# A change to a kernel

A Trainium2 kernel in Tile. Each change is traced through the code before it is run; then its result is given, and at the end why.

## The inputs

From the reference program:

~~~python
D_MODEL = 1024
BATCH = 1
SEQ = 1024
DEPTH = 2
GRID_W = 64
CTX_LEN = 256
D_FF = 4 * D_MODEL
EPS = 1e-6
N_EVEN = (DEPTH + 1) // 2
N_ODD = DEPTH // 2
MLSTM_HEADS = 6
MLSTM_DH = 128
D_A = MLSTM_HEADS * MLSTM_DH
D_B = D_MODEL - D_A
FNET_GROUPS = 4
FNET_GC = D_B // FNET_GROUPS
MLSTM_CHUNK = 64
QK_CONV_W = 3
EVEN_IN = 4 * D_A + 4 * MLSTM_HEADS + D_B
DIFF_HEADS = 6
DIFF_DH = 64
DIFF_DV = 2 * DIFF_DH
D_C = DIFF_HEADS * DIFF_DV
D_D = D_MODEL - D_C
CONV_W = 31
ODD_IN = 3 * D_C + 2 * D_D
Q_BLOCK = 128
ROPE_BASE = 10000.0
kernel_name = "hybrid_mlstm_fnet_diffattn_conformer_dit"
_first_inputs = setup_inputs
_narrow_inputs = setup_inputs
~~~

The reference program's inputs, by name, type and shape:

~~~text
x: float32 [1, 1024, 1024]
c: float32 [1, 1024]
ctx: float32 [1, 256, 1024]
c_ctx: float32 [1024]
w_mod: float32 [2, 1024, 6144]
b_mod: float32 [2, 6144]
g_norm: float32 [2, 2, 1024]
w_in_even: float32 [1, 1024, 3352]
b_gate: float32 [1, 24]
w_qk_conv: float32 [1, 3, 1536]
g_mlstm_head: float32 [1, 768]
w_out_even: float32 [1, 1024, 1024]
w_in_odd: float32 [1, 1024, 2816]
lam_p: float32 [1, 4, 64]
g_subln: float32 [1, 128]
w_dw: float32 [1, 31, 256]
g_conv_ln: float32 [1, 256]
b_conv_ln: float32 [1, 256]
w_out_odd: float32 [1, 1024, 1024]
w_ff1: float32 [2, 1024, 4096]
w_ff2: float32 [2, 4096, 1024]
g_final: float32 [1024]
~~~

## The kernel

This version passes the check below. Parts that the changes do not touch are left out, as marked.

~~~python
import math
from contextlib import ExitStack, nullcontext
import numpy as np
import concourse.bass as bass
from concourse import mybir
from concourse.masks import make_identity
F32 = mybir.dt.float32
F32R = mybir.dt.float32r
AF = mybir.ActivationFunctionType
ALU = mybir.AluOpType
PSUM = bass.MemoryType.PSUM
DRAM = bass.MemoryType.DRAM
ADD, SUB, MUL, MAX, MIN = ALU.add, ALU.subtract, ALU.mult, ALU.max, ALU.min
P = 128
D = 1024
KT = D // P
T_LAT, T_CTX = 1024, 256
NTOK = T_LAT + T_CTX
NCH = NTOK // P
EPS = 1e-6
TBS = [(0, 512), (512, 512), (1024, 256)]
HB = 3
OUT1 = (6, 7, 0, 1, 2, 3, 4, 5)
# ... lines 24 to 29 stand in the diff
def body(tc, A, out):
    with ExitStack() as es:
        trunk(tc, es, A, out)
def flat(t):
    return t.rearrange("p a b c -> p (a b c)")
def trunk(tc, es, A, out):
    nc = tc.nc
    act, dve, pool, pe, sp = nc.scalar, nc.vector, nc.gpsimd, nc.tensor, nc.sync
    cst = es.enter_context(tc.tile_pool(name="cst", bufs=1))
    wp = es.enter_context(tc.tile_pool(name="wp", bufs=1))
    ap_ = es.enter_context(tc.tile_pool(name="acts", bufs=1))
    psa = es.enter_context(tc.tile_pool(name="psa", bufs=3, space=PSUM))
    psb_stack = es.enter_context(ExitStack())
    cur = {"psb": psb_stack.enter_context(tc.tile_pool(name="psb", bufs=4, space=PSUM))}
    dram = es.enter_context(tc.tile_pool(name="dram", bufs=1, space=DRAM))
    def f(ap):
        return ap.bitcast(F32)
    ident = cst.tile([P, P], F32, name="ident")
    make_identity(nc, ident)
    ones = cst.tile([P, P], F32, name="ones")
    nc.any.memset(ones, 1.0)
    oneD = cst.tile([P, 1], F32, name="oneD")
    nc.any.memset(oneD, 1.0 / D)
    vec = cst.tile([P, NVEC], F32, name="vec")
    sp.dma_start(vec, A["vec"])
    def col(i):
        return vec[:, i:i + 1]
    def acc(w=512):
        t = psa.tile([P, 512], F32, tag="acc", name="acc")
        return t[:, :w]
    def aux(name="aux"):
        return cur["psb"].tile([P, 512], F32, tag="aux", name=name)
    def lone():
        return cur["psb"].tile([P, 512], F32, tag="lone", bufs=1, name="lone")
    def wstage(src, shape):
        st = wp.tile([P, 1024], F32, tag="st", bufs=3, name="st")
        n = int(np.prod(shape))
        v = st[:, :n]
        if len(shape) == 2:
            v = v.rearrange("p (a b) -> p a b", b=shape[1])
        sp.dma_start(v, src)
        return v
    nsplit = [0]
    def wsplit(v, shape, pl=None, tag="wa", bufs=3):
        pl = pl or wp
        n = int(np.prod(shape))
        hi = pl.tile([P, 1024], F32R, tag=tag + "h", bufs=bufs, name=tag + "h")[:, :n]
        lo = pl.tile([P, 1024], F32R, tag=tag + "l", bufs=bufs, name=tag + "l")[:, :n]
        if len(shape) == 2:
            hi = hi.rearrange("p (a b) -> p a b", b=shape[1])
            lo = lo.rearrange("p (a b) -> p a b", b=shape[1])
        act.copy(hi, v)
        dve.tensor_sub(lo, v, f(hi))
        return hi, lo
    def wload(src, shape, pl=None, tag="wa", bufs=3):
        return wsplit(wstage(src, shape), shape, pl, tag, bufs)
    def actpair(tb, pl=None, pre="a", bufs=(32, 8)):
        pl = pl or ap_
        if tb == 2:
            t = pl.tile([P, 512], F32R, tag=pre + "2", bufs=bufs[1], name=pre + "2")
            return t[:, :256], t[:, 256:]
        t = pre + "5"
        hi = pl.tile([P, 512], F32R, tag=t, bufs=bufs[0], name=t)
        lo = pl.tile([P, 512], F32R, tag=t, bufs=bufs[0], name=t)
        return hi, lo
    def mm3(ps, lhs, rhs, first, last):
        (lh, ll), (rh, rl) = lhs, rhs
        pe.matmul(ps, lh, rh, start=first, stop=False)
        pe.matmul(ps, lh, rl, start=False, stop=False)
        pe.matmul(ps, ll, rh, start=False, stop=last)
    def strm(tb):
        return 1 if tb == 2 else 0
    def proj(ps, w, h, order=range(KT)):
# ... lines 103 to 113 left out
    def mod_half(l, ch, h, st_fn, bank):
        ps = bank()
        for k in range(KT):
            v = st_fn(A["w_mod"][l, k, :, ch, h * 512:(h + 1) * 512]).rearrange("p (t j i) -> p t j i", j=4, i=32)
# ... lines 118 to 128 left out
    def mod_steps_dve(l, ch, ns, load, nk):
        b0 = V_BM + (l * 6 + ch) * 8
        for q in range(4):
            sc = cst.tile([P, 512], F32, tag="dg", name="sc")
            av = [cst.tile([P, 256], F32, tag="mt", name="av"), sc[:, 0:256]]
            for k0 in range(0, KT, nk):
                w = load(A["w_mod"][l, k0:k0 + nk, :, ch, q * 256:(q + 1) * 256].rearrange("k p c -> p k c"), (nk, 256))
                for k in range(k0, k0 + nk):
# ... lines 137 to 141 left out
                    yield
# ... lines 143 to 152 left out
            yield
# ... lines 154 to 158 left out
    def sq_acc(tmp, x, k, tot):
        w = x.shape[-1]
        if k == 0:
            act.activation(tot[:, :w], x, AF.Square)
        else:
            s = tmp()
            act.activation(s[:, :w], x, AF.Square)
# ... lines 166 to 168 left out
    def rstd_steps(tot, w, scale_col, aux=aux):
# ... lines 170 to 180 left out
        yield
        pe.matmul(pr[:, :w], ones, dg[:, :n, :], start=True, stop=True)
        yield pr
    def rstd_of(*a):
        *_, pr = rstd_steps(*a)
        return pr
    later = []
    def norm_later(tot, w, bank, sink):
        def steps():
            yield 3
            st = rstd_steps(tot, w, oneD, bank)
            next(st)
            yield 5
            sink(next(st))
        g = steps()
        later.append([next(g), g])
    def passed(us):
        for e in list(later):
            e[0] -= us
            if e[0] <= 0:
                e[0] = next(e[1], None)
                if e[0] is None:
                    later.remove(e)
    def drain():
        while later:
            passed(100)
    def norm_apply(tmp, x, r, l, n, k, s, tb):
        w = x.shape[-1]
# ... lines 209 to 211 left out
        hi, lo = actpair(tb)
        act.activation(hi, t, AF.Identity, bias=b)
        dve.scalar_tensor_tensor(lo, t, b, f(hi), ADD, SUB)
        return hi, lo
    hT = {}
    eg = ExitStack()
    pf4 = eg.enter_context(tc.tile_pool(name="four", bufs=1, side="right", reuse_waits="tile"))
    bg = pf4.tile([P, 24], F32, name="bg")
    sp.dma_start(bg, A["b_gate"].partition_broadcast(P))
    with tc.tile_pool(name="start", bufs=1) as p0, tc.tile_pool(name="startw", bufs=1) as p0w:
        xs = {(k, tb): p0.tile([P, TBS[tb][1]], F32, name=f"x{k}_{tb}") for tb in (0, 1, 2) for k in range(KT)}
        def tmp():
            return p0.tile([P, 512], F32, tag="tmp", bufs=8, name="tmp")
        def st0(src):
            t = p0w.tile([P, 512], F32, tag="wm", bufs=8, name="wm")
            sp.dma_start(t, src)
            return t
        def load_xs(tb):
            o, w = TBS[tb]
            for k in range(KT):
                sp.dma_start(xs[k, tb], A["xT"][:, k, o:o + w])
# ... lines 233 to 243 left out
        for h in (0, 1):
            mod_half(0, 1, h, st0, aux)
            for a, b in ((0, 3), (3, 6), (6, 8))[2 * h:2 * h + 2]:
                wgf.append(wload(A["w_gf"][:, a:b, :], (b - a, 280)))
# ... lines 248 to 250 left out
        for tb in (1, 2):
            load_xs(tb)
        for tb in (1, 2):
            apply0(tb, rstd0(tb), range(KT))
    rb = dram.tile([3, NCH, 2, 2, 2, P], F32, name="rb")
    dc = dram.tile([12, NCH], F32, name="dc")
    hraw = dram.tile([6, P, NTOK], F32, name="hraw")
    og = dram.tile([6, P, NTOK], F32, name="og")
    yf = dram.tile([2, P, NTOK], F32, name="yf")
# ... lines 260 to 266 left out
        tb, off = (c // 4, c % 4 * P) if c < 8 else (2, (c - 8) * P)
        return tb, off
    QS = P ** -0.5
    with ExitStack() as em, eg:
# ... lines 271 to 274 left out
        sp.dma_start(chd, A["chd"])
# ... lines 276 to 278 left out
        for c, ks in [(c, (0, 1, 2, 3)) for c in range(3)] + [(c, (4, 5, 6, 7)) for c in range(3)] + \
                [(c, range(KT)) for c in range(3, NCH)]:
            tb, off = tok(c)
            if c not in gps:
                gps[c] = acc(280)
            ps = gps[c]
            for k in ks:
                w = wgf[k // 3]
                mm3(ps, tuple(t[:, off:off + P] for t in hT[k, tb]), (w[0][:, k % 3, :], w[1][:, k % 3, :]),
# ... lines 288 to 290 left out
            with tc.high_priority():
                dve.tensor_add(G[:, c, :], ps[:, 0:24], bg)
                act.copy(fh[:, c, :], ps[:, 24:280])
# ... lines 294 to 365 left out
        def to_rb(kind, t):
            for d in range(2):
                for g in range(3):
                    a = 32 * d + 2 * g
                    sp.dma_start(rb[g, :, kind, d].rearrange("c h t -> h c t"), ch(t)[a:a + 2])
        for d in range(2):
            sp.dma_start(dc[6 * d:6 * d + 6, :], dcy[32 * d:32 * d + 6, :])
        sp.dma_start(decb, dc.partition_broadcast(P))
# ... lines 374 to 384 left out
        def qk_tile(dst, h, hh, wcol):
            w = wload(A["w_qk0"][wcol], (KT, P))
# ... lines 387 to 389 left out
            for tb, (o, n) in enumerate(TBS):
                ps = acc(n)
                proj(ps, w, [hT[k, tb] for k in range(KT)])
                b = 1 + o if tb < 2 else 3 + o
                act.copy(u[:, b:b + n], ps)
# ... lines 395 to 414 left out
        zl = [aux("zl") for _ in range(4)]
        for k in range(8):
            th_, tl_ = wload(A["tabl"][k], (1024,))
# ... lines 418 to 421 left out
        def chan(zs, W, o0):
            n = W // 2
            for m in range(2):
                z0, y1 = (pm.tile([P, 512], F32, tag="ct", bufs=2, name="ct") for _ in range(2))
                z1, y0 = (pm.tile([P, 512], F32, tag="cy", bufs=2, name="cy") for _ in range(2))
                act.copy(z0[:, 0:n], zs[m][0])
                act.copy(z1[:, 0:n], zs[m][1])
# ... lines 429 to 432 left out
                act.copy(z0[:, 0:n], pp[:, :n])
# ... lines 434 to 437 left out
                sp.dma_start(yf[m, :, o0:o0 + n], y0[:, :n])
                sp.dma_start(yf[m, :, o0 + n:o0 + W], y1[:, :n])
        chan([zl[0:2], zl[2:4]], T_LAT, 0)
        th_, tl_ = wload(A["tabc"], (2, 256))
        zc = [aux("zc") for _ in range(2)]
# ... lines 443 to 449 left out
        def v_proj0(g):
            v = {}
            wv = [wload(A["w_v0"][g][:, a:a + 4, :], (4, 256)) for a in (0, 4)]
            for c in (9, 8, 7, 6, 5, 4, 3, 2, 1, 0):
                tb, off = tok(c)
                ps = acc(256)
                for kk in range(KT):
                    w = wv[kk // 4]
                    mm3(ps, tuple(t[:, off:off + P] for t in hT[kk, tb]),
# ... lines 459 to 461 left out
                act.copy(v[c][:, :, 0:P], ps.rearrange("p (h d) -> p h d", d=P))
# ... lines 463 to 465 left out
        def stm(src, shape):
            t = pb.tile([P, 1, 256], F32, tag="stm", bufs=3, name="stm")
            sp.dma_start(t, src)
            return t
        def all_mods():
            for l, c in ((0, 2), (0, 4), (0, 3), (0, 5)):
                yield from mod_steps_dve(l, c, 2, stm, 1)
        mods = all_mods()
        def mods_on(n):
            with tc.high_priority(offset=-400):
                for _ in range(n):
                    next(mods, None)
        def st_update(g, c, d, k, v, old):
# ... lines 479 to 490 left out
            if old is None:
                act.copy(new, pv3(pu))
# ... lines 493 to 498 left out
        def mlstm(g, q, k, v):
            order_b = (9, 8, 7, 6, 5, 4, 3, 2, 1, 0)
            order_f = (8, 9, 0, 1, 2, 3, 4, 5, 6, 7)
            cb, st = {}, None
            for c in order_b:
                cb[c] = st
                if c != 0:
                    st = st_update(g, c, 1, k, v, st)
                    mods_on(2)
            cf = None
            for c in order_f:
                tb, off = tok(c)
                bc = pb.tile([P, 2, 2, 2, P], F32, tag="bc", bufs=2, name="bc")
                sp.dma_start(bc, rb[g, c].partition_broadcast(P))
# ... lines 513 to 527 left out
                for d in range(2):
# ... lines 529 to 539 left out
                    pn.append(ps)
# ... lines 541 to 550 left out
                for hh in range(2):
# ... lines 552 to 554 left out
                    act.activation(jk, ht[:, hh, :], AF.Square, accum_out=ss[:, hh:hh + 1])
# ... lines 556 to 566 left out
                sp.dma_start(hraw[2 * g:2 * g + 2, :, c * P:(c + 1) * P].rearrange("h p t -> p h t"), ho)
        def o_tile(w, h, tb):
            o, n = TBS[tb]
            ps = acc(n)
# ... lines 571 to 583 left out
        for h in range(3):
            w = wload(A["w_o0"][h], (KT, P))
            for tb in (0, 1, 2):
                o_tile(w, h, tb)
        wo = [wload(A["w_o0"][h], (KT, P)) for h in (3, 4, 5)]
        for tb in (0, 1, 2):
            for h in (3, 4, 5):
                o_tile(wo[h - 3], h, tb)
    class Res:
        def __init__(self, l, tmp):
            self.l, self.tmp, self.x, self.tot, self.bank = l, tmp, {}, {}, lone
        def update(self, ps, ch, fo, tb, norm, seg=None):
# ... lines 596 to 598 left out
            with tc.high_priority():
                dve.scalar_tensor_tensor(xt, ps, mod[:, self.l, ch, fo, s:s + 1], xt, MUL, ADD)
            if norm:
# ... lines 602 to 604 left out
                with tc.high_priority() if seg else nullcontext():
                    sq_acc(self.tmp, xt, fo, self.tot[key])
        def out_mm(self, w, cat, fo, tb, order):
            ps = acc(TBS[tb][1])
            proj(ps, w, [cat[k, tb] for k in range(KT)], order)
            self.update(ps, 2, fo, tb, True)
            passed(TBS[tb][1] / 100)
        def norm2(self, tb, h2):
# ... lines 613 to 615 left out
            norm_later(self.tot[tb], TBS[tb][1], self.bank, sink)
    def mlp(res, pf, pw, p2, tbs, h2, segs, finish, pre, lead, side):
        l = res.l
        nh = A["ff1"].shape[1]
        first = nh % HB or HB
        blocks = [list(range(first))] + [list(range(b, b + HB)) for b in range(first, nh, HB)]
        def load(hd, w1, w2):
            if hd not in w1:
                w1[hd] = wload(A["ff1"][l, hd], (KT, P))
            if hd not in w2:
                w2[hd] = wload(A["ff2"][l, hd], (1024,), pw, "wb")
        def up(w1, tb):
            n = TBS[tb][1]
            ps = acc(n)
            proj(ps, w1, [h2[k, tb] for k in range(KT)])
            r = pf.tile([P, 512], F32, tag="s5", bufs=13, name="s5")[:, :n]
            act.activation(r, ps, AF.Relu)
            act.activation(r, r, AF.Square)
            hi, lo = actpair(tb, p2 if tb == 2 else pf, "s", (13, 3))
            act.copy(hi, r)
            dve.tensor_sub(lo, r, f(hi))
            passed(n / 100)
            return hi, lo
        def down(blk, w2, s, fo, seg, norm):
            tb, a, n = seg
            ps = aux("ff2")[:, :n]
            for j, hd in enumerate(blk):
                mm3(ps, tuple(t[:, fo * P:(fo + 1) * P] for t in w2[hd]), tuple(t[:, a:a + n] for t in s[hd, tb]),
                    j == 0, j == len(blk) - 1)
            res.update(ps, 5, fo, tb, norm, seg if norm else None)
            passed(len(blk) * n / 800)
        def ups(blk, w1, w2, s, tb):
            for hd in blk:
                load(hd, w1, w2)
                s[hd, tb] = up(w1[hd], tb)
        torder = list(dict.fromkeys(g[0] for g in segs))
        w1, w2, s = {}, {}, {}
        for i, tb in enumerate(torder):
            for bi, blk in enumerate(blocks[:lead]):
                if lead > 1:
# ... lines 656 to 658 left out
                ups(blk, w1, w2, s, tb)
                if bi == 0 and i + 1 < len(torder) and pre:
                    pre[torder[i + 1]]()
                for fo in range(KT):
                    down(blk, w2, s, fo, (tb, 0, TBS[tb][1]), False)
        for blk in blocks[lead:-1]:
            w1, w2, s = {}, {}, {}
            for hd in blk:
                load(hd, w1, w2)
                for tb in tbs:
                    s[hd, tb] = up(w1[hd], tb)
            for fo in range(KT):
                for _ in range(3):
                    next(side, None)
                for tb in tbs:
                    down(blk, w2, s, fo, (tb, 0, TBS[tb][1]), False)
        for _ in side:
            pass
        blk = blocks[-1]
        w1, w2, s = {}, {}, {}
        two = len(torder) == 2
        ups(blk, w1, w2, s, torder[0])
        for i, tb in enumerate(torder):
            if i + 1 < len(torder):
                ups(blk[:1] if two else blk, w1, w2, s, torder[i + 1])
            elif two:
                ups(blk[1:], w1, w2, s, tb)
            for seg in segs:
                if seg[0] == tb:
                    for fo in range(KT):
                        down(blk, w2, s, fo, seg, True)
                    norm_later(res.tot[seg], seg[2], acc if two and seg == segs[-1] else lone,
                               lambda r, seg=seg: finish(seg, r))
        drain()
    def split_act(t, tb):
        hi, lo = actpair(tb)
        act.copy(hi, t)
        dve.tensor_sub(lo, t, f(hi))
        return hi, lo
    xd = dram.tile([P, KT, T_LAT], F32, name="xd")
    h1 = {}
    with ExitStack() as ef:
        pfw, pfx, pf, pfy = (ef.enter_context(tc.tile_pool(name=n, bufs=1, reuse_waits="tile"))
                             for n in ("ffw0", "ffx0", "ff0", "ffy0"))
        def tmp():
            return pf.tile([P, 512], F32, tag="s5", bufs=13, name="s5")
        def cat0(k, tb):
            o, w = TBS[tb]
            a = tmp()[:, :w]
            if k < 6:
                b = tmp()[:, :w]
                sp.dma_start(a, hraw[k, :, o:o + w])
                sp.dma_start(b, og[k, :, o:o + w])
                dve.scalar_tensor_tensor(a, b, 1.0, a, ADD, MUL)
            else:
                sp.dma_start(a, yf[k - 6, :, o:o + w])
# ... lines 715 to 718 left out
        ws = [wload(A["w_out0"][fo], (KT, P)) for fo in range(2)]
        for tb in (0, 1, 2):
            for k in order:
                cat[k, tb] = cat0(k, tb)
        for tb in (0, 1, 2):
# ... lines 724 to 727 left out
        for fo in range(5):
            w = ws[fo] if fo < 2 else wload(A["w_out0"][fo], (KT, P))
            for tb in (0, 1, 2):
                o, n = TBS[tb]
                for k in range(fo * 2, min(8, fo * 2 + 2)):
                    sp.dma_start(res.x[k, tb], A["xT"][:, k, o:o + n])
                res.out_mm(w, cat, fo, tb, order)
        wl = [wload(A["w_out0"][fo], (KT, P), pfw, "wb") for fo in range(5, 8)]
        h2 = {}
        for tb in (0, 2, 1):
# ... lines 738 to 740 left out
        def fin0(seg, r):
            tb, o, w = seg[0], *TBS[seg[0]]
            for k in range(KT):
                if tb < 2:
                    sp.dma_start(xd[:, k, o:o + w], res.x[k, tb])
                h1[k, tb] = norm_apply(tmp, res.x[k, tb], r, 1, 0, k, strm(tb), tb)
        def mods1():
            for c in (1, 0, 2, 4, 3, 5):
                yield from mod_steps_dve(1, c, 2 if c < 2 else 1, wstage, 4)
            mod_affine(1, 0)
            mod_affine(1, 1, 1)
        mlp(res, pf, pfw, pfy, (0, 1, 2), h2, [(tb, 0, TBS[tb][1]) for tb in (0, 2, 1)], fin0, None, 1,
            mods1())
    lam_init = 0.8 - 0.6 * math.exp(-0.3 * 1)
    ha = dram.tile([6, P, T_LAT], F32, name="ha")
    yd = dram.tile([2, P, T_LAT], F32, name="yd")
    qd = dram.tile([3, 4, 2, 2, 32, T_LAT], F32R, name="qd")
    kd = dram.tile([3, 4, 2, 2, 32, NTOK], F32R, name="kd")
# ... lines 759 to 761 left out
    pc = er.enter_context(tc.tile_pool(name="proj1", bufs=1, side="right", reuse_waits="tile"))
    psb_stack.close()
    psb2 = e1.enter_context(tc.tile_pool(name="psb2", bufs=2, space=PSUM, reuse_waits="tile"))
    cur["psb"] = psb2
    pss = e1.enter_context(tc.tile_pool(name="pss", bufs=3, space=PSUM, reuse_waits="tile"))
# ... lines 767 to 775 left out
    sp.dma_start(lp, A["lam_p"].partition_broadcast(P))
# ... lines 777 to 780 left out
    dve.tensor_reduce(ls, lq, mybir.AxisListType.X, ADD)
# ... lines 782 to 788 left out
    def glu(m):
        wg = wload(A["w_glu"][2 + m], (KT, P))
        wa = wload(A["w_glu"][m], (KT, P))
# ... lines 792 to 794 left out
        for tb in (0, 1):
            o = TBS[tb][0]
            pg_, pa_ = acc(), acc()
# ... lines 798 to 800 left out
            proj(pa_, wa, hk(tb))
            dve.scalar_tensor_tensor(u[:, 15 + o:15 + o + 512], t, 1.0, pa_, ADD, MUL)
        return u
    def conv(m, u):
# ... lines 805 to 808 left out
        z.append(zm)
    def layernorm_silu(tb):
        o = TBS[tb][0]
        pmn = acc()
# ... lines 813 to 816 left out
        for m in range(2):
            dve.tensor_sub(z[m][:, o:o + 512], z[m][:, o:o + 512], pmn)
            act.activation(tq if m else zt, z[m][:, o:o + 512], AF.Square)
        dve.tensor_add(zt, zt, tq)
        yield
        st = rstd_steps(zt, 512, one256[:, 0:1], acc)
        next(st)
        yield
        r = next(st)
        for m in range(2):
# ... lines 827 to 832 left out
            sp.dma_start(yd[m, :, o:o + 512], v)
        yield
    def to_stack(dst, g, half, t, o, n, sc):
        hi = pc.tile([P, 512], F32R, tag="rh", bufs=2, name="rh")[:, :n]
        lo = pc.tile([P, 512], F32R, tag="rh", bufs=2, name="rh")[:, :n]
        act.activation(hi, t, AF.Copy, scale=sc)
        dve.scalar_tensor_tensor(lo, t, sc, f(hi), MUL, SUB)
        for kind, s in ((0, hi), (1, lo)):
            sp.dma_start(f(dst[g, :, kind, half, :, o:o + n]), f(s))
    def rope_proj(g, q):
        w = [wload(A["w_qk1"][q, g, half], (KT, P)) for half in range(2)]
        dst, sc = (kd, 1.0) if q else (qd, 0.125)
        for tb in ((0, 1, 2) if q else (0, 1)):
            o, n = TBS[tb]
            pA, pB = acc(n), acc(n)
            proj(pA, w[0], hk(tb))
            proj(pB, w[1], hk(tb))
            t = [pc.tile([P, 512], F32, tag="rt", bufs=3, name="rt")[:, :n] for _ in range(3 if tb < 2 else 2)]
            if tb == 2:
                act.copy(t[0], pA)
                act.copy(t[1], pB)
                to_stack(dst, g, 0, t[0], o, n, sc)
                to_stack(dst, g, 1, t[1], o, n, sc)
                yield
                continue
            c_, s_ = (pc.tile([P, 512], F32, tag=x, bufs=1, name=x) for x in ("rc", "rs"))
            sp.dma_start(c_, A["rope"][0, :, o:o + n])
            sp.dma_start(s_, A["rope"][1, :, o:o + n])
            dve.tensor_mul(t[0], pA, c_)
            dve.tensor_mul(t[1], pB, s_)
            dve.tensor_sub(t[2], t[0], t[1])
            dve.tensor_mul(t[0], pA, s_)
# ... lines 865 to 868 left out
            yield
    def v_proj(g):
        wv = [wload(A["w_v1"][g][:, a:a + 4, :], (4, 256)) for a in (0, 4)]
        v = {}
        for c in (0, 1, 2, 3, 8, 9, 4, 5, 6, 7):
            tb, off = tok(c)
            ps = acc(256)
            for kk in range(KT):
                w = wv[kk // 4]
                mm3(ps, tuple(t[:, off:off + P] for t in h1[kk, tb]),
                    (w[0][:, kk % 4, :], w[1][:, kk % 4, :]), kk == 0, kk == KT - 1)
            vt = pv.tile([P, 256], F32, tag="v", bufs=13, name="v")
            act.copy(vt, ps)
# ... lines 882 to 884 left out
    AX = mybir.AxisListType.X
    def attention(g, v, tb_major):
        K, Q = {}, {}
        its = [(0, 0), (1, 0), (1, 1), (0, 1)] if tb_major else [(hh, tb) for hh in (0, 1) for tb in (0, 1)]
        for hh, tb in its:
            o = TBS[tb][0]
            for m in range(2):
                if (hh, m) not in K:
                    K.pop((1 - hh, m), None)
                    K[hh, m] = pm.tile([P, NTOK], F32R, tag="K", bufs=3, name="K")
                    sp.dma_start(f(K[hh, m]), f(kd[g, 2 * hh + m].rearrange("a b i t -> (a b i) t")))
                Q[m] = pm.tile([P, 2, 512], F32R, tag="Q", bufs=3, name="Q")
                for kind in range(2):
                    src = qd[g, 2 * hh + m, kind].rearrange("b i t -> (b i) t")[:, o:o + 512]
                    for dup in range(2):
                        sp.dma_start(f(Q[m][64 * dup:64 * dup + 64, kind, :]), f(src))
            for qb in range(4):
                p = []
                Z = pt.tile([P, 2, 3], F32, tag="Z", bufs=3, name="Z")
                for m in range(2):
                    S, mx = [], pt.tile([P, 3], F32, tag="mx", bufs=3, name="mx")
                    for i, (a, n) in enumerate(SEG):
                        s_ = pss.tile([P, 512], F32, tag="S", name="S")[:, :n]
                        for kind in range(2):
                            pe.matmul(s_, Q[m][:, kind, qb * P:(qb + 1) * P], K[hh, m][:, a:a + n],
                                      start=(kind == 0), stop=(kind == 1))
                        dve.tensor_reduce(mx[:, i:i + 1], s_, AX, MAX)
                        S.append(s_)
# ... lines 913 to 915 left out
                    for i, (a, n) in enumerate(SEG):
                        act.activation(e[:, a:a + n], S[i], AF.Exp, bias=nm, accum_out=Z[:, m, i:i + 1])
                    p.append(e)
                zs = pt.tile([P, 4], F32, tag="zs", bufs=3, name="zs")
                dve.tensor_reduce(zs[:, 0:2], Z, AX, ADD)
# ... lines 921 to 925 left out
                for c0 in (0, 4, 8):
# ... lines 927 to 929 left out
                        pe.transpose(pT[:, (c - c0) * P:(c - c0 + 1) * P], p[0][:, c * P:(c + 1) * P], ident)
                    aT = pt.tile([P, 512], F32, tag="aT", bufs=3, name="aT")
                    act.copy(aT[:, :n * P], pT[:, :n * P])
                    po = aux("po") if po is None else po
                    for c in range(c0, c0 + n):
                        pe.matmul(po[:, 0:P], aT[:, (c - c0) * P:(c - c0 + 1) * P], v[c][:, hh * P:(hh + 1) * P],
                                  start=(c == 0), stop=(c == NCH - 1))
                ob = pt.tile([P, P], F32, tag="ob", bufs=2, name="ob")
                ss = pt.tile([P, 2], F32, tag="ss", bufs=2, name="ss")
                act.activation(ob, po[:, 0:P], AF.Square, scale=zs[:, 2:3], accum_out=ss[:, 0:1])
                dve.tensor_scalar(ss[:, 0:1], ss[:, 0:1], 1.0 / P, EPS, MUL, ADD)
                pool.tensor_tensor(ss[:, 1:2], ss[:, 0:1], nhalf[:, 0:1], ALU.pow)
                dve.tensor_mul(ss[:, 1:2], ss[:, 1:2], zs[:, 2:3])
                act.activation(ob, po[:, 0:P], AF.Copy, scale=ss[:, 1:2])
                pe.transpose(po[:, P:2 * P], ob, ident)
                oo = pt.tile([P, P], F32, tag="oo", bufs=2, name="oo")
                act.activation(oo, po[:, P:2 * P], AF.Copy, scale=gsl)
                t0 = o + qb * P
                sp.dma_start(ha[2 * g + hh, :, t0:t0 + P], oo)
                yield
    pt = e1.enter_context(tc.tile_pool(name="att", bufs=1, reuse_waits="tile"))
    def qk_proj1(g):
        for q in (1, 0):
            for _ in rope_proj(g, q):
                pass
    v = v_proj(0)
    u = [glu(0)]
    qk_proj1(0)
    conv(0, u[0])
    for _ in attention(0, v, False):
        pass
    u.append(glu(1))
    qk_proj1(1)
    v = v_proj(1)
    conv(1, u[1])
    for _ in attention(1, v, False):
        pass
    parts = {"K": rope_proj(2, 1), "Q": rope_proj(2, 0), "0": layernorm_silu(0), "1": layernorm_silu(1)}
    for c in "KK0K0Q01Q11":
        next(parts[c])
    v = v_proj(2)
    er.close()
    def cat1(k, tb):
        o, w = TBS[tb]
        a = wp.tile([P, 1024], F32, tag="st", bufs=3, name="st")[:, :w]
        sp.dma_start(a, (ha[k] if k < 6 else yd[k - 6])[:, o:o + w])
        return split_act(a, tb)
    px = es.enter_context(tc.tile_pool(name="x0", bufs=1, side="right", reuse_waits="tile"))
    res = Res(1, lambda: px.tile([P, 512], F32, tag="t", bufs=5, name="t"))
    cat, h2 = {}, {}
    def load_x(pl, tb, t, dt, src):
        o, w = TBS[tb]
# ... lines 982 to 989 stand in the diff
        res.update(ps, 2, fo, tb, b == KT)
        passed((b - a) * TBS[tb][1] / 800)
    def load_cat(tb, ks):
        for k in ks:
            cat[k, tb] = cat1(k, tb)
    res.bank = acc
    load_x(px, 0, "x", F32, xd)
    load_cat(0, OUT1[:6])
    for n, _ in enumerate(attention(2, v, True)):
        if n < 8:
            out_part(n, 0, 0, 6)
        elif n < 11:
            out_part(n - 8, 1, 0, 6)
        elif n < 15:
            for fo in (2 * n - 22, 2 * n - 21):
                out_part(fo, 0, 6, KT)
        if n == 3:
            load_cat(1, OUT1[:6])
            load_x(ap_, 1, "a2", F32R, xd)
# ... lines 1009 to 1015 stand in the diff
    def spill(k, tb):
        sp.dma_start(x2[:, k, tb * 512:tb * 512 + 512], res.x[k, tb])
    def osplit(pl, tag, bufs, v, b=None):
        hi, lo = (pl.tile([P, 512], F32R, tag=tag, bufs=bufs, name=tag) for _ in range(2))
        if b is None:
            act.copy(hi, v)
            dve.tensor_sub(lo, v, f(hi))
        else:
            act.activation(hi, v, AF.Identity, bias=b)
            dve.scalar_tensor_tensor(lo, v, b, f(hi), ADD, SUB)
        return hi, lo
    def scaled(k, tb, r):
        t = res.x[k, tb]
        dve.scalar_tensor_tensor(t, t, AB[:, 3, k, 0:1], r, MUL, MUL)
        return t
    def shift(k):
        return mod[:, 1, 3, k, 0:1]
    def right0(r):
        for op, k0 in (("1", 0), ("2", HK)):
            B[op] = [osplit(ap_, "a5", 32, scaled(k, 0, r), shift(k)) for k in range(k0, k0 + HK)]
    def right1(r):
        x, d = res.x, {}
        for k in range(HK):
            scaled(k, 1, r)
            dve.tensor_sub(x[k, 0], x[k, 1], x[k, 0])
# ... lines 1041 to 1050 stand in the diff
        B["7"] = [osplit(po_, "o", 20, x[k, 1], db[:, k:k + 1]) for k in range(HK)]
# ... lines 1052 to 1092 stand in the diff
            t[n] = f(px.tile([P, 512], F32, tag="x", bufs=8, name="x"))
            return t[n]
        def keep(n):
            return lambda ps: act.copy(e(n), ps)
        def square(n):
            dve.scalar_tensor_tensor(t[n], t[n], 0.0, t[n], MAX, MUL)
# ... lines 1099 to 1111 stand in the diff
                for n in ("11", "12", "21", "22"):
                    sp.dma_start(sd[2 * (j - NWP) + int(n[0]) - 1, int(n[1]) - 1], t[n])
                return
            def new(a, b):
                v = px.tile([P, 512], F32, tag="t", bufs=5, name="t")
                dve.tensor_sub(v, a, b)
                return v
            o = {"1": t["11"], "2": t["21"], "3": t["22"]}
            o["5"] = new(t["12"], t["11"])
            o["6"] = new(t["22"], o["5"])
            dve.tensor_sub(t["12"], t["22"], t["12"])
# ... lines 1123 to 1129 stand in the diff
        nb = {}
# ... lines 1131 to 1139 stand in the diff
            def g(ps):
# ... lines 1141 to 1151 stand in the diff
    for fo in range(3, KT):
        out_part(fo, 1, 0, 6)
    e1.close()
    psb3 = es.enter_context(tc.tile_pool(name="psb3", bufs=1, space=PSUM, reuse_waits="tile"))
    cur["psb"] = psb3
    res.bank = lone
    pfw, pf, po_ = (es.enter_context(tc.tile_pool(name=n, bufs=1, reuse_waits="tile")) for n in ("ffw1", "ff1", "ffo"))
    lead = [up_unit(j) for j in range(1)]
    drain()
# ... lines 1161 to 1167 stand in the diff
        lead.append(up_unit(j))
# ... lines 1169 to 1176 stand in the diff
    lead[2].store()
    for j in range(3, 16):
        u = up_unit(j)
        u.run(*WORDER)
        u.store()
    load_x(px, 0, "x", F32, x2)
# ... lines 1183 to 1193 stand in the diff
            s4[hd, tb] = osplit(*((ap_, "a5", 32) if tb else (po_, "o", 20)), v)
    def fin1(seg, r):
        tb, a, n = seg
        o = TBS[tb][0] + a
        for k in range(KT):
            t = res.x[k, tb][:, a:a + n]
            dve.scalar_tensor_tensor(t, t, col(V_GF + k), r[:, :n], MUL, MUL)
            sp.dma_start(out[:, k, o:o + n], t)
    segs = [(0, 0, 512), (1, 0, 256), (1, 256, 256)]
# ... lines 1203 to 1209 stand in the diff
            res.update(ps, 5, fo, tb, True, seg)
            passed(4 * n / 800)
        norm_later(res.tot[seg], n, acc if seg == segs[-1] else lone, lambda r, seg=seg: fin1(seg, r))
    drain()
def fourier_tables():
    def pos(T):
        t, k = np.arange(T)[:, None], np.arange(T // 2)[None, :]
        ang = 2 * np.pi * ((t * k) % T) / T
        c, s = np.cos(ang), np.sin(ang)
        s[:, 0] = 1.0 - 2.0 * (np.arange(T) % 2)
        return (np.concatenate([c, s], axis=1) / np.sqrt(T)).astype(np.float32)
    j = np.arange(64)
    ang = 2 * np.pi * (np.outer(j, j) % 64) / 64
    chd = np.zeros((P, 2, P), np.float32)
    for q, m in enumerate((np.cos(ang), np.sin(ang))):
        chd[0:64, q, 0:64] = chd[64:, q, 64:] = (m / 8.0).astype(np.float32)
    return pos(T_LAT).reshape(8, P, 1024), pos(T_CTX).reshape(2, P, 256).transpose(1, 0, 2), chd
def rope_tables():
    t = np.arange(T_LAT)
    inv = np.float32(10000.0) ** (-np.arange(16, dtype=np.float32) / np.float32(16))
    ang = np.concatenate([(t // 64).astype(np.float32)[:, None] * inv, (t % 64).astype(np.float32)[:, None] * inv], 1)
    ang = np.tile(ang.T, (4, 1))
    return np.stack([np.cos(ang), np.sin(ang)]).astype(np.float32)
def layout(inputs):
    i = {k: np.asarray(v) for k, v in inputs.items()}
    a = {}
    x = np.concatenate([i["x"][0], i["ctx"][0]], axis=0)
    a["xT"] = x.T.reshape(KT, P, NTOK).transpose(1, 0, 2)
    cols = [i["c"][0], i["c_ctx"], i["g_norm"], i["b_mod"], i["w_qk_conv"][0], i["g_mlstm_head"][0],
            i["g_subln"][0], i["w_dw"][0], i["g_conv_ln"][0], i["b_conv_ln"][0], i["g_final"]]
    a["vec"] = np.concatenate([v.reshape(-1, P) for v in cols], axis=0).T
    we = i["w_in_even"][0]
    def cols128(w):
        return w.reshape(KT, P, -1, P).transpose(2, 1, 0, 3)
    a["w_qk0"] = cols128(we[:, 0:1536])
    a["w_v0"] = we[:, 1536:2304].reshape(KT, P, 3, 256).transpose(2, 1, 0, 3)
    a["w_o0"] = cols128(we[:, 2304:3072])
    a["w_gf"] = we[:, 3072:3352].reshape(KT, P, 280).transpose(1, 0, 2)
    a["b_gate"] = i["b_gate"][0]
    a["tabl"], a["tabc"], a["chd"] = fourier_tables()
    a["w_out0"] = cols128(i["w_out_even"][0])
    a["w_out1"] = cols128(i["w_out_odd"][0])[:, :, OUT1, :]
    wo = i["w_in_odd"][0]
    a["w_glu"] = cols128(wo[:, 2304:2816])
    a["w_v1"] = wo[:, 1536:2304].reshape(KT, P, 3, 256).transpose(2, 1, 0, 3)
    a["w_qk1"] = wo[:, 0:1536].reshape(KT, P, 2, 3, 4, 2, 32).transpose(2, 3, 5, 1, 0, 4, 6)
# ... lines 1256 to 1266 stand in the diff
    import concourse.bacc as bacc
    import concourse.tile as tile
    from concourse.bass_utils import run_bass_kernel_spmd
    nc = bacc.Bacc("TRN2", target_bir_lowering=False, num_devices=1, dynamic_dma_scratch_size=1024)
    arrays, A = {}, {}
    for n, v in layout(inputs).items():
        arrays[f"in_{n}_dram"] = v
        A[n] = nc.dram_tensor(f"in_{n}_dram", v.shape, mybir.dt.from_np(v.dtype), kind="ExternalInput").ap()
    out = nc.dram_tensor("out_0_dram", (P, KT, T_LAT), F32, kind="ExternalOutput").ap()
    with tile.TileContext(nc) as tc:
        body(tc, A, out)
    r = run_bass_kernel_spmd(nc, [arrays], core_ids=[0])
    o = np.asarray(r.results[0]["out_0_dram"])
    return np.ascontiguousarray(o.transpose(2, 1, 0).reshape(1, T_LAT, D))
~~~

## The check

Each version is built for the chip and then run in the instruction-level simulator with its race detector on. The run must end, and the outputs must be finite and agree with the reference within bounds. A version can fail by a data race, a semaphore race, a deadlock, NaN or inf, wrong values, a read of memory that it has not written, or a refusal by the build. The simulator fills memory that was never written with NaN and refuses most reads of bytes that still belong to an earlier tile. Tile gives a tile its slot at its first write; tiles of one tag take their slots in the order in which the code first writes them, while other ready work may be reordered; a deadlock over slots is found when the kernel is built.

## Change 1, to the kernel above

~~~diff
--- before.py
+++ after.py
@@ -24,6 +24,7 @@
 DBLK = ((0, 1, 2), (3, 4, 5), (6, 7, 8), (9, 10, 11), (12, 13))
 NWP = 14
 WORDER = ("1", "5", "6", "3", "7", "2", "4")
+NSPLIT = 5
 V_C, V_CC, V_GN, V_BM, V_CONV, V_GH, V_GS, V_DW, V_LNG, V_LNB, V_GF = (
     0, 8, 16, 48, 144, 180, 186, 187, 249, 251, 253)
 NVEC = 261
@@ -982,8 +983,8 @@
         for k in range(KT):
             res.x[k, tb] = f(pl.tile([P, w], dt, tag=t, bufs=8, name=t))
             sp.dma_start(res.x[k, tb], src[:, k, o:o + w])
-    def out_part(fo, tb, a, b):
-        w = wload(A["w_out1"][fo][:, a:b, :], (b - a, P))
+    def out_part(fo, tb, a, b, pl=None, tag="wa"):
+        w = wload(A["w_out1"][fo][:, a:b, :], (b - a, P), pl, tag)
         ps = acc(TBS[tb][1])
         for j in range(a, b):
             mm3(ps, (w[0][:, j - a, :], w[1][:, j - a, :]), cat[OUT1[j], tb], j == a, j == b - 1)
@@ -1009,7 +1010,7 @@
         elif n == 10:
             load_cat(0, OUT1[6:])
     x2 = dram.tile([P, KT, T_LAT], F32, name="x2")
-    sw = dram.tile([NWP, 7, P, 512], F32, name="sw")
+    sw = dram.tile([NWP, 7, 2, P, 512], F32R, name="sw")
     sd = dram.tile([4, 2, P, 512], F32, name="sd")
     HK = KT // 2
     B = {}
@@ -1041,10 +1042,10 @@
         B["5"] = [osplit(ap_, "a5", 32, x[k, 0]) for k in range(HK)]
         for k in range(HK):
             scaled(k + HK, 1, r)
-            pool.tensor_sub(x[k, 0], x[k + HK, 1], x[k, 0])
+            dve.tensor_sub(x[k, 0], x[k + HK, 1], x[k, 0])
         B["6"] = [osplit(po_, "o", 20, x[k, 0], shift(k + HK)) for k in range(HK)]
         B["3"] = [osplit(ap_, "a5", 32, x[k + HK, 1], shift(k + HK)) for k in range(HK)]
-        db = pf.tile([P, HK], F32, name="db")
+        db = pf.tile([P, 16], F32, name="db")[:, 0:HK]
         dve.tensor_sub(db, mod[:, 1, 3, HK:KT, 0], mod[:, 1, 3, 0:HK, 0])
         for k in range(HK):
             pool.tensor_sub(x[k, 1], x[k + HK, 1], x[k, 1])
@@ -1052,41 +1053,81 @@
         for k in range(HK):
             pool.tensor_sub(x[k + HK, 0], x[k + HK, 0], x[k, 0])
         B["4"] = [osplit(ap_, "a2", 8, x[k + HK, 0]) for k in range(HK)]
-    def left(s0, s1, m):
-        f0, f1 = (wp.tile([P, 1024], F32, tag="st", bufs=3, name="st")[:, :2 * m] for _ in range(2))
-        for t, s_ in ((f0, s0), (f1, s1)):
-            sp.dma_start(t, s_)
-        y = pf.tile([P, 1024], F32, tag="ws", bufs=1, name="ws")[:, :2 * m]
-        X = wsplit(f0, (2 * m,))
-        pool.tensor_add(y[:, :m], f1[:, :m], f1[:, m:])
-        pool.tensor_sub(y[:, m:], y[:, :m], f0[:, :m])
-        Y = wsplit(y, (2 * m,), pfw, "wb")
-        pool.tensor_sub(f1[:, :m], f0[:, :m], f1[:, :m])
-        pool.tensor_sub(f0[:, m:], f0[:, m:], y[:, m:])
-        V = wsplit(f0[:, m:], (m,), pfw, "wb")
-        Z = wsplit(f1, (2 * m,))
-        at = {"1": (X, 0), "2": (X, m), "5": (Y, 0), "6": (Y, m), "3": (V, 0), "7": (Z, 0), "4": (Z, m)}
-        return {op: tuple(t[:, a:a + m] for t in w) for op, (w, a) in at.items()}
-    def product(ps, op, Aop, Bop, first):
+    def left(load, n, eng):
+        def four(t):
+            return t[:, :2 * n * P].rearrange("p (e n c) -> p e n c", e=2, c=P)
+        def split(v, pl, tag):
+            e = v.shape[1]
+            hi, lo = (four(pl.tile([P, 1024], F32R, tag=tag + x, bufs=3, name=tag + x))[:, 0:e] for x in "hl")
+            act.copy(hi, v)
+            dve.tensor_sub(lo, v, f(hi))
+            return [(hi[:, i], lo[:, i]) for i in range(e)]
+        def raw(i):
+            t = four(wp.tile([P, 1024], F32, tag="st", bufs=3, name="st"))
+            load(i, t)
+            return t
+        ops = {}
+        f0 = raw(0)
+        ops["1"], ops["2"] = split(f0, wp, "wa")
+        yield ops
+        f1, y = raw(1), four(pf.tile([P, 1024], F32, tag="ws", bufs=1, name="ws"))
+        eng.tensor_add(y[:, 0], f1[:, 0], f1[:, 1])
+        eng.tensor_sub(y[:, 1], y[:, 0], f0[:, 0])
+        ops["5"], ops["6"] = split(y, pfw, "wb")
+        eng.tensor_sub(f1[:, 0], f0[:, 0], f1[:, 0])
+        eng.tensor_sub(f0[:, 1], f0[:, 1], y[:, 1])
+        ops["3"], = split(f0[:, 1:2], pfw, "wb")
+        ops["7"], ops["4"] = split(f1, wp, "wa")
+        yield ops
+    def up_left(j):
+        def load(i, t):
+            sp.dma_start(t, A["ff1"][1, 2 * j + i].rearrange("p (e n) c -> p e n c", e=2))
+        return left(load, HK, pool)
+    def down_left(blk, fo):
+        n, h = len(blk), 2 * blk[0]
+        def load(i, t):
+            for e in range(2):
+                sp.dma_start(t[:, e], A["ff2"][1, h + e:h + 2 * n:2, :, (fo + i) * P:(fo + i + 1) * P].rearrange(
+                    "h p c -> p h c"))
+        return left(load, n, dve)
+    def product(ps, op, Aop, Bop, first, js=None):
         n = len(Bop[op])
-        for j in range(n):
-            (lh, ll), (rh, rl) = (t[:, j * P:(j + 1) * P] for t in Aop[op]), Bop[op][j]
+        for j in js or range(n):
+            (lh, ll), (rh, rl) = (t[:, j] for t in Aop[op]), Bop[op][j]
             for i, (l_, r_) in enumerate(((lh, rh), (lh, rl), (ll, rh))):
                 pe.matmul(ps, l_, r_, start=bool(first) and j == 0 and i == 0, stop=j == n - 1 and i == 2,
                           skip_group_check=True)
-        passed(0.68 * n)
+        passed(0.68 * len(js or range(n)))
     BANK = {"1": ("a", 1), "6": ("a", 0), "7": ("a", 0), "4": ("a", 0), "5": ("b", 1), "3": ("b", 0), "2": ("d", 1)}
     class Unit:
-        def __init__(self, Aop, done):
-            self.A, self.done, self.ps = Aop, done, {}
+        def __init__(self, left, done):
+            self.left, self.done, self.ps = left, done, {}
+            self.A = next(left)
+        def bank(self, op):
+            b, first = BANK[op]
+            if first:
+                self.ps[b] = acc() if b == "a" else cur["psb"].tile([P, 512], F32, tag="bd", bufs=4, name="bd")
+            return self.ps[b], first
+        def finish(self, op, ps):
+            with tc.high_priority():
+                self.done[op](ps)
         def run(self, *ops):
             for op in ops:
-                bank, first = BANK[op]
-                if first:
-                    self.ps[bank] = acc() if bank == "a" else cur["psb"].tile([P, 512], F32, tag=bank, bufs=2, name=bank)
-                product(self.ps[bank], op, self.A, B, first)
-                with tc.high_priority():
-                    self.done[op](self.ps[bank])
+                if op not in self.A:
+                    next(self.left)
+                ps, first = self.bank(op)
+                product(ps, op, self.A, B, first)
+                self.finish(op, ps)
+    def together(units, op):
+        for u in units:
+            if op not in u.A:
+                next(u.left)
+        banks = [u.bank(op) for u in units]
+        for j in range(HK):
+            for u, (ps, first) in zip(units, banks):
+                product(ps, op, u.A, B, first, (j,))
+        for u, (ps, _) in zip(units, banks):
+            u.finish(op, ps)
     def up_unit(j):
         t = {}
         def e(n):
@@ -1099,13 +1140,17 @@
         def plus(n):
             def g(ps):
                 dve.tensor_add(t[n], t[n], ps)
-                square(n)
+                if n == "11":
+                    act.activation(t[n], t[n], AF.Relu)
+                    act.activation(t[n], t[n], AF.Square)
+                else:
+                    square(n)
             return g
         def last(ps):
             act.activation(e("21"), ps, AF.Relu)
         done = {"1": keep("11"), "5": keep("22"), "6": keep("12"), "3": plus("12"), "7": plus("22"), "2": plus("11"),
                 "4": last}
-        u = Unit(left(*(A["ff1"][1, 2 * j + i].rearrange("p a b -> p (a b)") for i in range(2)), 512), done)
+        u = Unit(up_left(j), done)
         def store():
             act.activation(t["21"], t["21"], AF.Square)
             if j >= NWP:
@@ -1123,7 +1168,13 @@
             o["7"] = t["12"]
             o["4"] = new(t["21"], o["6"])
             for i, op in enumerate(WORDER):
-                sp.dma_start(sw[j, i], o[op])
+                v = o[op]
+                if i < NSPLIT:
+                    hi = po_.tile([P, 512], F32R, tag="o", bufs=20, name="o")
+                    act.copy(hi, v)
+                    sp.dma_start(f(sw[j, i, 0]), f(hi))
+                    dve.tensor_sub(v, v, f(hi))
+                sp.dma_start(f(sw[j, i, 1]), v)
         u.store = store
         return u
     def down_ops(blk):
@@ -1131,9 +1182,16 @@
         for i, op in enumerate(WORDER):
             nb[op] = []
             for j in blk:
-                v = px.tile([P, 512], F32, tag="t", bufs=5, name="t")
-                sp.dma_start(v, sw[j, i])
-                nb[op].append(osplit(*((ap_, "a5", 32) if i < 4 else (po_, "o", 20)), v))
+                at = (ap_, "a5", 32) if i < 4 else (po_, "o", 20)
+                if i < NSPLIT:
+                    w = tuple(at[0].tile([P, 512], F32R, tag=at[1], bufs=at[2], name=at[1]) for _ in range(2))
+                    for e in range(2):
+                        sp.dma_start(f(w[e]), f(sw[j, i, e]))
+                else:
+                    v = px.tile([P, 512], F32, tag="t", bufs=5, name="t")
+                    sp.dma_start(v, f(sw[j, i, 1]))
+                    w = osplit(*at, v)
+                nb[op].append(w)
         return nb
     def down_unit(blk, fo):
         def upd(*to):
@@ -1141,11 +1199,10 @@
                 for k, tb in to:
                     dve.scalar_tensor_tensor(res.x[k, tb], ps, mod[:, 1, 5, k, 0:1], res.x[k, tb], MUL, ADD)
             return g
-        n, o = len(blk), 2 * blk[0] * P
-        h = fo + HK
+        h = fo + 1
         done = {"1": upd((fo, 0)), "6": upd((fo, 1)), "7": upd((h, 1)), "4": upd((h, 0)), "5": upd((h, 1)),
                 "3": upd((fo, 1)), "2": upd((fo, 0))}
-        return Unit(left(*(A["ff2w"][k, :, o:o + 2 * n * P] for k in (fo, h)), n * P), done)
+        return Unit(down_left(blk, fo), done)
     for k in range(KT):
         spill(k, 0)
     norm_later(res.tot[0], 512, res.bank, right0)
@@ -1161,7 +1218,7 @@
     lead[0].run("1", "2")
     load_cat(1, OUT1[6:])
     for fo in range(KT):
-        out_part(fo, 1, 6, KT)
+        out_part(fo, 1, 6, KT, pfw, "wb")
         spill(fo, 1)
     norm_later(res.tot[1], 512, res.bank, right1)
     for j in (1, 2):
@@ -1169,8 +1226,7 @@
         lead[j].run("1", "2")
     drain()
     for op in "56374":
-        for u in lead[:2]:
-            u.run(op)
+        together(lead[:2], op)
     for u in lead[:2]:
         u.store()
     lead[2].run(*"56374")
@@ -1183,11 +1239,11 @@
     load_x(ap_, 1, "a2", F32R, x2)
     for blk in DBLK:
         B = down_ops(blk)
-        for fo in range(HK):
+        for fo in range(0, KT, 2):
             down_unit(blk, fo).run(*WORDER)
     s4, w4 = {}, []
     for hd in range(4):
-        w4.append(wload(A["ff2s"][hd], (1024,), *((None, "wa") if hd % 2 else (pfw, "wb"))))
+        w4.append(wload(A["ff2"][1, 2 * NWP + hd], (1024,), *((None, "wa") if hd % 2 else (pfw, "wb"))))
         for tb in (0, 1):
             v = px.tile([P, 512], F32, tag="t", bufs=5, name="t")
             sp.dma_start(v, sd[hd, tb])
@@ -1203,7 +1259,7 @@
     for seg in segs:
         tb, a, n = seg
         for fo in range(KT):
-            ps = cur["psb"].tile([P, 512], F32, tag="bd"[fo % 2], bufs=2, name="ps")[:, :n]
+            ps = cur["psb"].tile([P, 512], F32, tag="bd", bufs=4, name="ps")[:, :n]
             for hd in range(4):
                 mm3(ps, tuple(t[:, fo * P:(fo + 1) * P] for t in w4[hd]), tuple(t[:, a:a + n] for t in s4[hd, tb]),
                     hd == 0, hd == 3)
@@ -1256,11 +1312,7 @@
     a["lam_p"] = i["lam_p"][0]
     a["rope"] = rope_tables()
     a["ff1"] = np.stack([cols128(i["w_ff1"][l]) for l in range(2)])
-    f2 = i["w_ff2"].reshape(2, -1, P, D)
-    a["ff2"] = f2[:1]
-    hd = [2 * j + e for b in DBLK for e in range(2) for j in b]
-    a["ff2w"] = f2[1, hd].reshape(len(hd), P, KT, P).transpose(2, 1, 0, 3).reshape(KT, P, -1)
-    a["ff2s"] = f2[1, 2 * NWP:]
+    a["ff2"] = i["w_ff2"].reshape(2, -1, P, D)
     a["w_mod"] = i["w_mod"].reshape(2, KT, P, 6, D)
     return {k: np.ascontiguousarray(v) for k, v in a.items()}
 def kernel(**inputs):
~~~

### Trace

1. Diff, hunk by hunk.
   - a) `NSPLIT = 5`, a new constant.
   - b) `out_part` gains `pl`, `tag`, so its split halves may go to `pfw`/"wb".
   - c) `sw` becomes `[NWP, 7, 2, P, 512]` F32R in DRAM.
   - d) `right1`: one subtraction moves from `pool` to `dve`; `db` becomes a slice of a `[P, 16]` tile.
   - e) `left` becomes a generator over `load`, with tags "st" (3), "wa", "wb", "ws". `up_left` and `down_left` are new, and `product` takes `js`.
   - f) `Unit` holds the generator and advances it on demand; `together` is new; tags "b" and "d" merge into "bd" (4).
   - g) `plus("11")` uses `act` twice.
   - h) `store` writes hi, through "o" tiles, and the remainder to `sw`; `down_ops` reads them.
   - i) `down_unit` pairs `fo` with `fo + 1`; the loop steps by 2; weights come from `ff2`.
   - j) `out_part(fo, 1, 6, KT, pfw, "wb")`; the lead loop calls `together(lead[:2], op)`.
   - k) `layout` drops `ff2w` and `ff2s`.

2. `up_left` shapes. `A["ff1"][1, 2*j+i]` is (128, 8, 128). With `e=2` the view is (128, 2, 4, 128), and `four(t)` with n=4 takes 2·4·128 = 1024 columns as the same shape. Operand "1" is the first four k-tiles of head 2j and "2" the last four, as `m = 512` gave before. Shapes agree.

3. `down_left`. For `blk=(0,1,2)`, e=0 takes rows 0:6:2 = 0,2,4 and e=1 takes 1:6:2 = 1,3,5, n=3 each. For the last block (12,13), h=24: rows 24,26 and 25,27. The columns are `fo+i`, and `h = fo + 1` in `down_unit` matches. `fo` runs 0,2,4,6, so all eight outputs are covered. The four heads 28..31 come from `2 * NWP + hd`. No index strays.

4. `sw`: is every slice read also written? WORDER positions 0..4 write `sw[j,i,0]` and `sw[j,i,1]`; positions 5 and 6 write only `sw[j,i,1]`. `down_ops` reads both halves for `i < NSPLIT` and `sw[j, i, 1]` otherwise. j runs 0..13 in both. Nothing unwritten is read.

5. In-place `dve.tensor_sub(v, v, f(hi))`: does it spoil another operand? `o["6"]` and `o["4"]` are formed before the loop, and the seven tiles t11, t21, t22, t12 and three "t" tiles are distinct. The remainder sent on is plain fp32, and keeping more bits does not hurt the sum. Harmless.

6. Tag "o": `right1` fills B["6"] and B["7"], 4 pairs each, 16 of 20 slots, leaving four for the hi tiles of `store`, each freed after its DMA and the subtraction that reads it. In `down_ops`, positions 4..6 with three j take 3·3·2 = 18. "a5" takes 4·3·2 = 24 of 32. Counts fit.

7. PSUM: "bd" with 4 bufs equals the old 2+2 banks. Leads 0, 1 and 2 each hold one `acc` from "1" to "4", three of `psa`'s three; `together` adds two "bd" for "5". The "d" banks end with op "2". No bank is short here.

8. `together`/`product`: `js=(0,)` is truthy, so `start` falls only on j 0 of a bank's first operand and each unit has its own bank. Bop length is 4 = HK. Arithmetic is unchanged.

9. Now tag "st" under the lazy generator. `Unit.__init__` runs `self.A = next(left)`, which goes only to the first `yield ops`: `f0 = raw(0)` takes an "st" tile and `split(f0, wp, "wa")` reads it. After that yield f0 is still wanted, by `eng.tensor_sub(y[:, 1], y[:, 0], f0[:, 0])`, `eng.tensor_sub(f1[:, 0], f0[:, 0], f1[:, 0])` and the update of `f0[:, 1]`. So each unit keeps one "st" slot until its second stage runs. How many units can be in that state?

10. Run the lead code.
    - `lead = [up_unit(j) for j in range(1)]`: f0 of unit 0 takes one slot. `lead[0].run("1", "2")` finds both keys in `self.A`, so the second stage does not run.
    - `load_cat(1, OUT1[6:])` takes two "st" tiles and `out_part(fo, 1, 6, KT, pfw, "wb")` eight more through `wstage`; these are freed after their splits and rotate through the other two slots.
    - j=1: `lead.append(up_unit(j))` takes a slot for f0 of unit 1; `run("1", "2")` again leaves stage two unrun.
    - j=2: f0 of unit 2 takes the third slot.
    - All three slots (`bufs=3`) now hold f0 of units 0, 1, 2.

11. Next comes `together(lead[:2], "5")`. "5" is not in `u.A`, so `next(u.left)` for unit 0 reaches `raw(1)`, a fourth "st" tile whose DMA is its first write. Can any slot come free? Unit 0's f0 is freed only after the subtraction using y, and y comes from `eng.tensor_add(y[:, 0], f1[:, 0], f1[:, 1])`, which reads that unwritten f1. Unit 1's f0 waits for unit 1's f1, later in the same tag. Unit 2's f0 waits for `lead[2].run(*"56374")`, whose f1 is later still. Reordering other work cannot help, since first writes within a tag keep code order and f0 of unit 2 precedes f1 of unit 0.

12. Could f0 be dead by some other route? The names `f0[:, 0]` and `f0[:, 1]` are views of the same "st" tile, not of the "wa" copies. Before the change `left` ran whole at construction, so f0 and f1 of a unit were both finished before the next unit's tiles. The hold across units is new, and the cycle has no exit.

13. Other tags in the same place: "wb" needs four pairs for the two units with three slots, but the fourth (operand "3" of unit 1) waits only for operands "5" and "6" of unit 0, whose products precede it on the PE. No second cycle there. A lone later unit (j ≥ 3, and `down_unit`) holds only f0 and f1, so it has room.

14. Weighing: indices, DRAM coverage, PSUM counts and in-place updates hold. The "st" cycle is met on every schedule, since it rests on three live f0 tiles, three slots and the fixed first-write order. It would be found while the kernel is built, before any value is computed. The forecast is a deadlock over slots.

Verdict before the run: it deadlocks (chance of passing: 4 in 100).

### Result

The version deadlocked.

~~~text
DeadlockException: Deadlock detected!
Tile st_23253 (needed by I-23254, InstDMACopy from kernel.py::1084) is waiting for a slot of tag 'st' (without tag= or offset=, a tile's tag is its name) of pool 'wp' (bufs=3); all of that tag's slots are held by st_22866, st_23058, st_23109.
Tile a2_25690 (needed by I-25691, InstDMACopy from kernel.py::985) is waiting for a slot of tag 'a2' (without tag= or offset=, a tile's tag is its name) of pool 'acts' (bufs=8); all of that tag's slots are held by a2_23234, a2_23235, a2_23238, a2_23239, a2_23242, a2_23243, a2_23246, a2_23247.
Tile a5_25706 (needed by I-25708, InstDMACopy from kernel.py::1189) is waiting for a slot of tag 'a5' (without tag= or offset=, a tile's tag is its name) of pool 'acts' (bufs=32); all of that tag's slots are held by a5_22758, a5_22759, a5_22763, a5_22764, a5_22768, a5_22769, a5_22773, a5_22774, a5_22778, a5_22779, a5_22783, a5_22784, a5_22788, a5_22789, a5_22793, a5_22794, a5_23152, a5_23153, a5_23156, a5_23157, a5_23160, a5_23161, a5_23164, a5_23165, a5_23192, a5_23193, a5_23196, a5_23197, a5_23200, a5_23201, a5_23204, a5_23205.
If the tiles on a line above must be live at the same time, raise bufs= for their tag or give some of them another tag.
  line 1328, in kernel: with tile.TileContext(nc) as tc:
~~~

## Trying a fix

Steps 9 to 12 found this fault. Holders st_22866, st_23058 and st_23109 are the f0 tiles of leads 0, 1 and 2, and st_23253 is lead 0's f1. A repair must release one f0 before lead 2 takes its own; the a2 and a5 lines belong to later loads.

~~~diff
--- before.py
+++ after.py
@@ -1222,4 +1222,5 @@
         spill(fo, 1)
     norm_later(res.tot[1], 512, res.bank, right1)
+    next(lead[0].left)
     for j in (1, 2):
         lead.append(up_unit(j))
~~~

Lead 0's f0 and f1 now finish before leads 1 and 2 take theirs, so lead 1's f1 finds the third "st" slot. In "wa", Z of lead 0 and X of leads 1 and 2 make three. In "wb", the fourth pair waits only for operands "5" and "6" of lead 0. No space is added. The main risk is a hidden fault in the new sw path or the shared "bd" banks, which the build had not yet cleared. Chance of passing: 80 in 100.

The patched version passed the check.

The run confirms that resuming lead 0 early cures the deadlock in the simulator's check; nothing was run on a chip. It tested neither "wb" nor "bd" alone. Lead 0's second stage no longer waits until `together` asks for it; it now comes before leads 1 and 2 are built, though still after `lead[0].run("1", "2")`. A repair did not have to "release one f0": a fourth "st" slot, if SBUF has room for it, would also break the cycle. Nor must lead 0 "finish before leads 1 and 2 take theirs": lead 1's f0 can take the third slot meanwhile.

## Why change 1 failed

The rule: a slot is held until its tile's last use, and the first writes of one tag keep code order. A parked generator therefore counts against `bufs` with every tile that it will still read. Before the change `left` yielded nowhere, so all readers of a unit's two staging tiles came in code order before the next unit asked for one, and those readers waited on no later staging tile.

On a chip. The build stops while the instructions are being ordered, so no program exists and nothing reaches a chip.

The trace in hindsight. Step 12 said too much of the old code: f0 and f1 of a unit were not "both finished before the next unit's tiles". Their uses only came first in code order, and the next unit's f0 could take the third slot while they were live. The forecast did not rest on this. Steps 9 to 11 decided the case: one surviving f0 per lead, three leads against `bufs=3`, and `raw(1)` of unit 0 as the fourth tile. The recounts in steps 3, 6 and 7 hold: rows 0, 2, 4 and 24, 26; 16, 18 and 24 tiles; three `acc` banks. The doubts closed in steps 4, 5, 7, 8 and 13 sit in code that the patched version keeps, and the check reported no fault there, the fourth "wb" pair included. No second fault showed.

To carry over. When a helper that loads and consumes staging tiles becomes a generator resumed later, count for each tag the tiles still to be read at every yield, times the objects parked there, plus what the next stage loads. Compare that with the tag's `bufs`. A total above `bufs` is a warning and not yet a deadlock: it deadlocks when no held tile can be released without a later tile of that tag. The four "wb" pairs of step 13 exceed three slots and still pass, because operands "5" and "6" of unit 0 are used up without the fourth pair.
